# A change to a kernel

A Trainium2 kernel in raw Bass. Each change is traced through the code before it is run; then its result is given, and at the end why.

## The inputs

From the reference program:

~~~python
D_MODEL = 1024
BATCH = 1
SEQ = 256
DEPTH = 2
GROUP_WIDTH = D_MODEL // 2
D_MIX = 3 * GROUP_WIDTH
ATTN_HEADS = 4
ATTN_HEAD_DIM = GROUP_WIDTH // (2 * ATTN_HEADS)
Q_BLOCK = 128
SSD_HEAD_DIM = 64
SSD_HEADS = GROUP_WIDTH // SSD_HEAD_DIM
SSD_GROUPS = 2
SSD_STATE = 128
SSD_CONV = 4
SSD_CHUNK = 128
SSD_XBC = GROUP_WIDTH + 2 * SSD_GROUPS * SSD_STATE
SC_WIDTH = GROUP_WIDTH
SC_CONV = 3
D_FF = 2816
N_EXPERTS = 8
TOP_K = 2
D_FF_EXPERT = 3584
MOE_BLOCK = 256
EPS = 1e-6
QK_WIDTH = ATTN_HEADS * 2 * ATTN_HEAD_DIM
IN_WIDTHS = (QK_WIDTH, QK_WIDTH, ATTN_HEADS * 2 * ATTN_HEAD_DIM,
             GROUP_WIDTH, SSD_XBC, SSD_HEADS,
             SC_WIDTH, SC_WIDTH, SC_WIDTH)
IN_COLS = sum(IN_WIDTHS)
IN_SPLITS = tuple(int(v) for v in np.cumsum(IN_WIDTHS)[:-1])
kernel_name = 'hymba_style_diffattn_ssd_shortconv_moe'
~~~

The reference program's inputs, by name, type and shape:

~~~text
x: float32 [1, 256, 1024]
c: float32 [1, 1024]
w_mod: float32 [2, 1024, 6144]
b_mod: float32 [2, 6144]
norm_mix_pre: float32 [2, 1024]
norm_mix_post: float32 [2, 1024]
norm_ffn_pre: float32 [2, 1024]
norm_ffn_post: float32 [2, 1024]
w_in: float32 [2, 1024, 4616]
w_out: float32 [2, 1536, 1024]
lambda_qk: float32 [2, 4, 64]
attn_subln: float32 [2, 128]
ssd_conv_w: float32 [2, 4, 1024]
ssd_conv_b: float32 [2, 1024]
ssd_dt_bias: float32 [2, 8]
ssd_a_log: float32 [2, 8]
ssd_d: float32 [2, 8]
ssd_norm: float32 [2, 512]
sconv_w: float32 [2, 3, 512]
ffn_w1: float32 [1, 1024, 2816]
ffn_w3: float32 [1, 1024, 2816]
ffn_w2: float32 [1, 2816, 1024]
moe_router: float32 [1, 1024, 8]
moe_w1: float32 [1, 8, 1024, 3584]
moe_w3: float32 [1, 8, 1024, 3584]
moe_w2: float32 [1, 8, 3584, 1024]
~~~

## The kernel

This version passes the check below. Parts that the changes do not touch are left out, as marked.

~~~python
import math
from contextlib import ExitStack
import concourse.bass as bass
from concourse import mybir
ALU = mybir.AluOpType
ACT = mybir.ActivationFunctionType
AX = mybir.AxisListType
F32 = mybir.dt.float32
F32R = mybir.dt.float32r
I32 = mybir.dt.int32
U32 = mybir.dt.uint32
P = 128
EPS = 1e-6
NEG = -1e30
D = 1024
SEQ = 256
DEPTH = 2
# ... lines 18 to 20 left out
SH, SP_, SG, SN = 8, 64, 2, 128
# ... lines 22 to 26 left out
KT = D // P
TT = SEQ // P
NM = 6 * KT
# ... lines 30 to 34 left out
RING = 6
# ... lines 36 to 39 left out
NCH = FE // FCH
# ... lines 41 to 48 left out
LOOP_MIN, LOOP_MAX = 1 + NOTHER, 1 + NOTHER + EXTRA
G_SLOTS = (1 + NSMALL) * JOB_SLOTS
NQ = FF // 256
# ... lines 52 to 58 stand in the diff
NOUT = len(OUTS)
TOKEN_MAJOR = ("v", "z")
WOUT_ORDER = [4, 5, 0, 1, 2, 3]
# ... lines 62 to 114 left out
        for (kind, half), n in zip([("w1", 0), ("w1", 1), ("w3", 0), ("w3", 1), ("w2", 0), ("w2", 1)], behind):
# ... lines 116 to 144 left out
GROUP_ACT = steps_at((2, ("y0", 0)),
# ... lines 146 to 151 left out
                     (G_SLOTS, ("next", 0)), (G_SLOTS, ("raw", NSMALL - 1)))
GROUP_DVE = steps_at(*[(AT["S", "w3", c, 1] + lag(c), ("add", c)) for c in CS],
                     *[(s_at(c) + lag(c), ("act", c)) for c in CS], *[(s_at(NCH * j - 1) + 2, ("rows", j)) for j in range(1, NSMALL)],
                     *[(s_at(c) + lag(c) + 1, ("lo", c)) for c in CS],
                     *[(AT["B", "w3", ch, 1] + 2, ("bact", ch)) for ch in BS], *[(b_at(ch) + 2, ("blo", ch)) for ch in BS],
                     *[(AT["B", "w2", ch, 1] + 2, ("bsum", ch)) for ch in BS],
# ... lines 158 to 167 stand in the diff
    def split(l=0):
        if staged[0]:
            staged[0] -= 1
            s.append(("split", l, 0))
    def sums(l, v):
# ... lines 173 to 184 stand in the diff
    split()
    s.append(("modfin", 0, 0))
    for l in range(DEPTH):
        if l:
            s.append(("xn", l, 0))
            s.append(("xnT", l, 0))
        s.append(("norm", l, 0))
# ... lines 192 to 194 left out
                s.append(("mod",) + tiles[j] if name == "tile" else (name, l, j))
# ... lines 196 to 250 left out
                        s.append(("mod",) + tiles[made])
# ... lines 252 to 255 left out
RMS = ["pre_mix", "ssd", "attn", "post_mix", "pre_ffn", "post_ffn"]
# ... lines 257 to 260 left out
def build(nc, x, c, w_mod, b_mod, norm_mix_pre, norm_mix_post, norm_ffn_pre, norm_ffn_post,
# ... lines 262 to 266 left out
    def out_slot(l, i):
        kind, half = OUTS[i]
        if kind in TOKEN_MAJOR:
            return k_rows(w_in[l], half * 4, 4, OFF[kind], 512)
        return k_rows(w_in[l], 0, KT, OFF[kind] + 256 * half, 256)
    def mod_tile(l, i):
        return k_rows(w_mod[l], KT // PARTS * (i % PARTS), KT // PARTS, D * (i // PARTS), D)
    SCHED = schedule()
    of_step = {"out": out_slot,
               "wout": lambda l, n: k_rows(w_out[l], 2 * WOUT_ORDER[n], 2, 0, D),
               "up": lambda l, q: k_rows(ffn_w1[0], 0, KT, q * 256, 256),
               "gate": lambda l, q: k_rows(ffn_w3[0], 0, KT, q * 256, 256),
               "down": lambda l, q: k_rows(ffn_w2[0], 2 * q, 2, 0, D)}
    staged_src = [of_step[name](l, i) for name, l, i in SCHED if name in of_step]
# ... lines 281 to 302 stand in the diff
            JOB += [("w1", _ch, 0), ("w1", _ch, 1), ("w3", _ch, 0), ("w3", _ch, 1)]
        if _ch:
            JOB += [("w2", _ch - 1, 0), ("w2", _ch - 1, 1)]
    assert len(JOB) == JOB_SLOTS and JOB_SLOTS % RING == 0 and JOB_SLOTS % JSTAGES == 0
# ... lines 307 to 316 left out
    with ExitStack() as ctx:
        def sb(name, shape, dt=F32, stack=ctx):
            return stack.enter_context(nc.sbuf_tensor(name, shape, dt))
        def sem(name):
            return ctx.enter_context(nc.semaphore(name))
# ... lines 322 to 325 left out
        x_tok = sb("x_tok", [P, TT, D])
        xn = sb("xn", [P, TT, D])
        with ExitStack() as dense_in:
            h_hi = sb("h_hi", [P, KT, SEQ], F32R, dense_in)
            h_lo = sb("h_lo", [P, KT, SEQ], F32R, dense_in)
# ... lines 331 to 341 left out
        modc = sb("modc", [P, DEPTH, NM])
        acol = sb("acol", [P, DEPTH, 2, KT])
# ... lines 344 to 346 left out
        c_act = sb("c_act", [P, KT])
# ... lines 348 to 371 left out
        rstd = sb("rstd", [P, DEPTH * len(RMS), 8])
# ... lines 373 to 375 left out
        hT = qk
# ... lines 377 to 379 left out
        PADU = SCONV - 1
# ... lines 381 to 465 left out
        ps = ctx.enter_context(nc.psum_tensor("ps", [P, 8, 512], F32))
        def pair(b):
            return ps[:, b:b + 2, :].rearrange("p b n -> p (b n)")
        def mod_bank(l, v):
            if (l, v) == LATE:
                return 6
            return 3 if l and v < FINS[1, 0][1] else 2
        mod_order = [(l, i) for name, l, i in SCHED if name == "modcol"]
        assert mod_order == [(l, i) for l in range(DEPTH) for i in range(12)]
        mod_tiles = [(l, i) for name, l, i in SCHED if name == "mod"]
        def whole_vector(n):
# ... lines 477 to 487 stand in the diff
        UPB, GATEB, TPB, YB = 0, 1, 2, 4
        XB, IDXB = [3, 6], 7
# ... lines 490 to 492 left out
        def ahead_landed(job):
            return 0 if isinstance(job, int) else job * (16 * JOB_SLOTS // RING) + 16 * G_SLOTS // RING
# ... lines 495 to 503 left out
        landed = [sem(f"weights_landed{i}") for i in range(RING)]
        hi_ready = sem("hi_ready")
        lo_ready = sem("lo_ready")
        st_used = sem("st_used")
        c_landed = sem("c_landed")
        macc_ready = sem("macc_ready")
        mcol_done = sem("mcol_done")
        pe_mod_done = sem("pe_mod_done")
        x_landed = sem("x_landed")
        par_landed = sem("par_landed")
        wdt_landed = [sem("wdt_landed%d" % l) for l in range(DEPTH)]
# ... lines 515 to 521 left out
        lam_s = sem("lam_s")
        lam_e = sem("lam_e")
        mod_ready = sem("mod_ready")
# ... lines 525 to 536 stand in the diff
        proj_out = sem("proj_out")
        conv_acc = sem("conv_acc")
        conv_done = sem("conv_done")
        dt_mm = sem("dt_mm")
# ... lines 541 to 630 left out
        ROW_BMOD = 8
        GAIN = {"pre_mix": 0, "post_mix": 16, "pre_ffn": 32, "post_ffn": 48}
        ROW_CW = 64
        ROW_CB, ROW_SW, ROW_SN, ROW_AS = 0, 16, 40, 48
        DT_BIAS, A_LOG, D_SKIP = range(3)
        NOUT_Z = OUTS.index(("z", 1)) + 1
        NOUT_V = OUTS.index(("v", 1)) + 1
        NOUT_GB = OUTS.index(("gb", 1)) + 1
# ... lines 639 to 650 stand in the diff
                for i, (kind, ch, half) in enumerate(JOB):
                    s = (NS + i) % RING
                    sp.wait_ge(st_used, ahead(job) + (ND + i - RING + 1))
                    src = job_source(e, kind, ch, half)
                    sp.dma_start(ring[:, s, :].rearrange("p (a b) -> p a b", a=src.shape[1]),
                                 src).then_inc(landed[s], 16)
            load_expert(0, 0)
            sp.wait_ge(routed, 1)
            big, *smalls = [sp.value_load(ejob[0:1, i:i + 1], min_val=0, max_val=NE - 1) for i in range(1, 2 + NSMALL)]
            for g, (who, kind, ch, half) in enumerate(GROUP):
                s = (GN + g) % RING
                sp.wait_ge(st_used, GD + g - RING + 1)
                src = job_source(big if who == "B" else smalls[ch // NCH], kind, ch % NCH, half)
                sp.dma_start(ring[:, s, :].rearrange("p (a b) -> p a b", a=src.shape[1]),
                             src).then_inc(landed[s], 16)
# ... lines 666 to 669 left out
            for t in range(TT):
                sp.wait_ge(x_ready, TT * (2 * DEPTH - 1) + t + 1)
                sp.dma_start(out.rearrange("b (t p) d -> p (b t) d", p=P)[:, t, :], x_tok[:, t, :]).then_inc(stored, 16)
            sp.wait_ge(stored, 16 * TT)
        @block.gpsimd
        def _(pool):
# ... lines 676 to 696 left out
            def serve_rms(l, name, n):
# ... lines 698 to 701 left out
                nc.gpsimd.tensor_tensor(rstd[:, r, 0:n], msq[:, r, 0:n], neghalf[:, 0:n],
                                        ALU.pow).then_inc(rstd_ready, 1)
            def serve_blocks(l, name):
                r = rq(l, name)
                for t in range(TT):
# ... lines 707 to 709 left out
                    nc.gpsimd.tensor_tensor(rstd[:, r, t:t + 1], msq[:, r, t:t + 1], neghalf[:, 0:1],
                                            ALU.pow).then_inc(xr_ready, 1)
# ... lines 712 to 769 left out
        def _(act):
# ... lines 771 to 783 left out
            for tile, row, src in loads:
                act.dma_start(praw[row:row + src.shape[0], tile, :], src).then_inc(par_landed, 16)
# ... lines 786 to 795 left out
            nc.scalar.copy(mask_r[:], maskT[:]).then_inc(keep_ready, 1)
# ... lines 797 to 806 left out
            def copy_projection(l, i):
                kind, half = OUTS[i]
                if kind in TOKEN_MAJOR and not half:
                    return
                act.wait_ge(st_used, through("out", l, i))
                if kind == "v":
                    nc.scalar.copy(v_tok[:], ps[:, 0:TT, :]).then_inc(proj_out, 2)
# ... lines 814 to 818 left out
                dst = {"xbc": convT, "q": qT, "k": kT, "gc": gcT, "gb": gbT, "u": uT[:, :, PADU:]}[kind][:, two, :]
                nc.scalar.copy(dst, ps[:, i % 2, :].rearrange("p (j n) -> p j n", j=2)).then_inc(proj_out, 1)
            n_split = 0
            n_mix = 0
            for name, l, i in SCHED:
                if name == "split":
                    n, k = stream_of[n_split], n_split
                    act.wait_ge(landed[n % RING], 16 * (n // RING + 1))
                    if k >= STAGES:
                        act.wait_ge(st_used, k - STAGES + 1)
                    nc.scalar.copy(st_hi[k % STAGES][:], ring[:, n % RING, :]).then_inc(hi_ready, 1)
# ... lines 830 to 837 left out
                elif name == "xn":
                    for t in range(TT):
                        if l or i:
                            act.wait_ge(x_ready, TT * (2 * l + i - 1) + t + 1)
                        elif t == 0:
                            act.wait_ge(x_landed, 16)
# ... lines 844 to 851 stand in the diff
                    act.wait_ge(conv_acc, 4 * l + i + 1)
                    nc.scalar.activation(convT[:, 2 * i:2 * i + 2, :], cacc[:], ACT.Silu).then_inc(conv_done, 1)
# ... lines 854 to 867 left out
                elif name == "dec_exp":
                    act.wait_ge(row_done, 2 * l + i + 1)
                    for h in range(SH):
                        last = nc.scalar.activation(decay[:, h, :], pair(4)[:, h * P:(h + 1) * P], ACT.Exp,
                                                    bias=nacum[:, i, h:h + 1])
                    last.then_inc(dec_ready, 1)
                elif name == "y":
                    if i == 0:
                        act.wait_ge(y_done, 2 * l + 1)
                        nc.scalar.copy(prev[:], ps[:, 5, :]).then_inc(state_ready, 1)
# ... lines 878 to 881 left out
                elif name == "sconv_split":
                    act.wait_ge(sconv_ready, 2 * l + i + 1)
                    nc.scalar.copy(sc_hi[:, 2 * i:2 * i + 2, :], gbT[:, 2 * i:2 * i + 2, :]).then_inc(mixh_ready, 1)
                elif name == "exp":
                    n = P * (i % TT + 1)
                    act.wait_ge(sm_ready, NU * l + i + 1)
                    for m in range(2):
                        nc.scalar.activation(e_sb[:, i % 2, m, 0:n], s_sb[:, i % 2, m, 0:n], ACT.Exp,
                                             bias=nb[:, i % 2, m:m + 1], scale=-1.0,
                                             accum_out=es[:, i % 2, m:m + 1])
                    nc.scalar.drain().then_inc(e_ready, 1)
                elif name == "pt_out":
                    n = P * (i % TT + 1)
                    act.wait_ge(pt_done, NU * l + i + 1)
                    nc.scalar.copy(ptT[:, i % 2, 0:n], ps[:, 7, 0:n]).then_inc(pt_ready, 1)
# ... lines 897 to 907 left out
                elif name == "attmix":
                    act.wait_ge(attT, l + 1)
                    for t in range(TT):
                        nc.scalar.activation(att_hi[:, :, t * P:(t + 1) * P],
                                             ps[:, 6 + t, :].rearrange("p (h n) -> p h n", h=HEADS),
                                             ACT.Identity, scale=subc[:, l:l + 1]).then_inc(mixh_ready, 1)
                elif name == "ssdT":
                    act.wait_ge(ssdT, l + 1)
                    for j in range(4):
                        last = nc.scalar.activation(h_hi[:, 4 + j, :], pair(4)[:, j * SEQ:(j + 1) * SEQ], ACT.Identity,
                                                    scale=col(2, ROW_SN + 4 * l + j))
# ... lines 919 to 974 left out
            def expert(job, first):
                def split(i):
# ... lines 977 to 1017 left out
            for g in range(G_SLOTS):
# ... lines 1019 to 1023 left out
                for step, c in GROUP_ACT.get(g, ()):
                    if step == "y0":
                        act.wait_ge(st_used, GD)
                        act.wait_ge(y_free, 1)
                        nc.scalar.copy(y_e[:], pair(YB)).then_inc(ye_out, 1)
                    elif step == "s1":
                        act.wait_ge(st_used, GD + AT["S", "w1", c, 1] + 1)
                        if c:
                            act.wait_ge(s_t1, c)
                        nc.scalar.copy(s_up, ps[:, SUP, :]).then_inc(s_out, 1)
                    elif step == "s3":
                        act.wait_ge(st_used, GD + AT["S", "w3", c, 1] + 1)
                        if c:
                            act.wait_ge(s_tp, c)
                        nc.scalar.copy(s_gate, ps[:, SGATE, :]).then_inc(s_out, 1)
# ... lines 1039 to 1041 left out
                    elif step == "hi":
                        act.wait_ge(s_ac, c + 1)
                        if c:
                            act.wait_ge(st_used, GD + AT["S", "w2", c - 1, 1] + 1)
                        nc.scalar.copy(sa[:, :, 0:SMALL], s_act.rearrange("p (k n) -> p k n", n=SMALL)).then_inc(s_th, 1)
                    elif step == "rows":
                        gathered_small(5 + c, SUP)
                    elif step == "raw":
                        act.wait_ge(st_used, GD + sum_at(c) + 1)
                        if c:
                            act.wait_ge(ssum_done, c)
                        nc.scalar.copy(s_raw, pair(YB)).then_inc(sraw_ready, 1)
                    elif step == "sum":
# ... lines 1055 to 1057 left out
                        nc.scalar.copy(s_sum[0:SMALL, :], pair(YB)[0:SMALL, :]).then_inc(ssum_out, 1)
                    elif step == "bsilu":
                        act.wait_ge(st_used, GD + AT["B", "w1", c, 1] + 1)
# ... lines 1061 to 1064 left out
                    elif step == "bhi":
                        if c:
                            act.wait_ge(st_used, GD + AT["B", "w2", c - 1, 1] + 1)
                        for t in range(TT):
                            act.wait_ge(b_tp, TT * c + t + 1)
                            nc.scalar.copy(a_hi[:, t], ps[:, t, :].rearrange("p (k n) -> p k n", k=4)).then_inc(b_th, 1)
# ... lines 1071 to 1075 left out
            act.wait_ge(st_used, n_jobs * JOB_SLOTS + (G_SLOTS + ND))
            nc.scalar.copy(y_e[:, 0:512], ps[:, YB, :]).then_inc(ye_half, 1)
            act.wait_ge(sT_done, 1)
            nc.scalar.copy(selT[:].rearrange("p t n -> p (t n)"), ps[:, IDXB, 0:TT * P]).then_inc(sT_ready, 1)
# ... lines 1080 to 1083 left out
        def _(dve):
# ... lines 1085 to 1087 left out
            def heads(a):
                return a.rearrange("p (h n) -> p h n", h=SH)
            def raw(a):
                return a.bitcast(F32)
            def norm(l, s):
                n = 2 * l + s
                split_too = (l, s) != (1, 1)
                for g in range(5):
                    if g < 4:
                        dve.wait_ge(xnT_ready, 4 * n + g + 1)
                        for j in range(2):
                            kt = 2 * g + j
                            nc.vector.tensor_scalar(hT[:, kt, :], ps[:, norm_bank(l, s, g), j * SEQ:(j + 1) * SEQ],
                                                    acol[:, l, s, kt:kt + 1], modc[:, l, 3 * KT * s + kt:3 * KT * s + kt + 1],
                                                    ALU.mult, ALU.add)
                        nc.vector.drain().then_inc(hT_ready, 1)
                    if g and split_too:
                        k = slice(2 * g - 2, 2 * g)
                        dve.wait_ge(hh_ready, 4 * n + g)
                        nc.vector.tensor_tensor(h_lo[:, k, :], hT[:, k, :], raw(h_hi[:, k, :]), ALU.subtract).then_inc(hl_ready, 1)
            def normalised(l, s):
                name = ("pre_mix", "pre_ffn")[s]
                r = rq(l, name)
                for t in range(TT):
                    dve.wait_ge(xr_ready, block_of(l, name, t))
                    nc.vector.tensor_scalar(xn[:, t, :], x_tok[:, t, :], rstd[:, r, t:t + 1], None, ALU.mult)
                    nc.vector.drain().then_inc(xn_ready, 1)
            def gated(t, part, gate):
                nc.vector.tensor_tensor(xn[:, t, :], part, gate[:], ALU.mult)
                nc.vector.drain()
            def added(l, name, t):
                dve.wait_ge(xr_ready, block_of(l, name, t))
                nc.vector.scalar_tensor_tensor(out=x_tok[:, t, :], in0=xn[:, t, :], scalar=rstd[:, rq(l, name), t:t + 1],
                                               in1=x_tok[:, t, :], op0=ALU.mult, op1=ALU.add)
# ... lines 1122 to 1131 left out
            for name, l, i in SCHED:
                if name == "split":
                    n, k = stream_of[n_split], n_split
                    dve.wait_ge(hi_ready, k + 1)
                    if k >= STAGES:
                        dve.wait_ge(st_used, k - STAGES + 1)
                    nc.vector.tensor_tensor(ring_lo[:, n % RING, :], ring[:, n % RING, :], raw(st_hi[k % STAGES][:]),
                                            ALU.subtract).then_inc(lo_ready, 1)
                    n_split += 1
                elif name == "mod":
                    n = stream_of_mod[n_macc]
                    vector = 6 * l + i // PARTS
                    dve.wait_ge(landed[n % RING], 16 * (n // RING + 1))
                    if i % PARTS == 0 and vector >= 2:
# ... lines 1146 to 1154 stand in the diff
                        else:
                            nc.vector.tensor_scalar(acc, w[:, k, :], c_act[:, kt:kt + 1], None, ALU.mult)
                    nc.vector.drain().then_inc(macc_ready, 1)
                    n_macc += 1
                elif name == "modfin":
# ... lines 1160 to 1162 left out
                    bias = modc[:, 0, a:b] if (l, i) == (0, 0) else cols(0, ROW_BMOD + NM * l + a, b - a)
# ... lines 1164 to 1173 left out
                    nc.vector.drain().then_inc(mod_ready, 1)
                elif name == "xn":
                    normalised(l, i)
                elif name == "norm":
                    norm(l, i)
                elif name == "params":
# ... lines 1180 to 1187 stand in the diff
                    nc.vector.drain()
                    nc.vector.tensor_reduce(lams[:], lamp[:], AX.X, ALU.add).then_inc(lam_s, 1)
                    dve.wait_ge(lam_e, 1)
                    nc.vector.tensor_tensor(nlam[:], lame[:, :, 1], lame[:, :, 0], ALU.subtract)
                    nc.vector.drain()
                    for ll in range(DEPTH):
# ... lines 1194 to 1215 left out
                elif name == "dt_sp":
                    dve.wait_ge(dt_mm, l + 1)
                    bias = small[:, DT_BIAS, SH * l:SH * (l + 1)].unsqueeze(1).to_broadcast([P, TT, SH])
# ... lines 1219 to 1555 left out
            def expert(job, first):
                def split(i):
# ... lines 1558 to 1608 left out
            for g in range(G_SLOTS):
# ... lines 1610 to 1614 left out
                for step, c in GROUP_DVE.get(g, ()):
# ... lines 1616 to 1640 left out
                    elif step == "blo":
                        for t in range(TT):
                            dve.wait_ge(b_th, TT * c + t + 1)
                            nc.vector.tensor_tensor(a_lo[:, t], ps[:, t, :].rearrange("p (k n) -> p k n", k=4),
                                                    raw(a_hi[:, t]), ALU.subtract).then_inc(b_tl, 1)
                    elif step == "bsum":
                        for n_half, t in enumerate(half_order(c)):
                            if n_half == 0:
                                dve.wait_ge(b_done, c + 1)
                            else:
                                dve.wait_ge(st_used, GD + AT["B", "w2", c, 1] + 1)
# ... lines 1652 to 1676 left out
            dve.wait_ge(st_used, n_jobs * JOB_SLOTS + (G_SLOTS + ND))
# ... lines 1678 to 1683 left out
            dve.wait_ge(grow_ready, 2 * DEPTH)
# ... lines 1685 to 1690 left out
        def _(pe):
            used = [0]
            def weights(l, name, i):
# ... lines 1694 to 1696 left out
                a = staged_src[k].shape[1]
                return [s.rearrange("p (a b) -> p a b", a=a)
                        for s in (st_hi[k % STAGES][:], ring_lo[:, stream_of[k] % RING, :])]
            mm = nc.tensor.matmul
            def product(dst, left, right, start, stop):
                (lh, ll), (rh, rl) = left, right
# ... lines 1703 to 1708 stand in the diff
                s = slice(t * P, (t + 1) * P)
                if tile < 4:
                    return att_hi[:, tile, s], att_lo[:, tile, s]
                if tile >= 8:
                    return sc_hi[:, tile - 8, s], sc_lo[:, tile - 8, s]
                return h_hi[:, tile, s], h_lo[:, tile, s]
# ... lines 1715 to 1717 left out
            def keep_busy(bank, n):
                for _ in range(n):
                    mm(ps[:, bank, :], ident_r[:], mask_r[:].unsqueeze(1).to_broadcast([P, 4, P]), start=True, stop=True)
            n_pemod = 0
            for name, l, i in SCHED:
                if name == "pemod":
                    n = stream_of_pe[n_pemod]
                    n_pemod += 1
                    pe.wait_ge(c_ready, 1)
                    pe.wait_ge(landed[n % RING], 16 * (n // RING + 1))
# ... lines 1728 to 1737 stand in the diff
                    if (l, i) == (0, 2 * FINS[0, 1][0]):
                        pe.wait_ge(mod_ready, 1)
                    if (l, i) == (0, 2 * FINS[0, 3][0]):
# ... lines 1741 to 1743 left out
                    pe.wait_ge(macc_ready, whole_vector(6 * l + v))
# ... lines 1745 to 1753 left out
                elif name == "xnT":
# ... lines 1755 to 1757 left out
                    elif l:
                        pe.wait_ge(grow_ready, 2)
                    for t in range(TT):
# ... lines 1761 to 1767 stand in the diff
                                kt = 2 * g + j
                                last = nc.tensor.transpose(
                                    ps[:, norm_bank(l, i, g), j * SEQ + t * P:j * SEQ + (t + 1) * P],
                                    xn[:, t, kt * P:(kt + 1) * P], ident[:])
                            if t == TT - 1:
                                last.then_inc(xnT_ready, 1)
                elif name == "norm":
                    n = 2 * l + i
# ... lines 1776 to 1782 stand in the diff
                    if kind in TOKEN_MAJOR:
                        if half == 0 and n:
                            pe.wait_ge(proj_out, n)
                        wh, wl = weights(l, name, i)
                        for t in range(TT):
                            for k in range(4):
                                kt = 4 * half + k
                                s = slice(t * P, (t + 1) * P)
                                last = product(ps[:, t, :], (h_hi[:, kt, s], h_lo[:, kt, s]), (wh[:, k, :], wl[:, k, :]),
                                               kt == 0, kt == KT - 1)
                        last.then_inc(st_used, 1)
                    else:
                        if n >= 2:
# ... lines 1796 to 1805 stand in the diff
                elif name == "dt":
                    pe.wait_ge(wdt_landed[l], 16)
                    for t in range(TT):
                        for k in range(KT):
                            last = mm(ps[:, SSDB, DTC + SH * t:DTC + SH * (t + 1)], hT[:, k, t * P:(t + 1) * P], wdt[:, l, k, :],
                                      start=(k == 0), stop=(k == KT - 1))
                    last.then_inc(dt_mm, 1)
                elif name == "cum":
# ... lines 1814 to 1816 left out
                    mm(ps[:, SSDB, ALC:ALC + SH], ones[:], dA[:, 0, :], start=True, stop=True).then_inc(cum_done, 1)
# ... lines 1818 to 1897 left out
                elif name == "grow":
                    if i == 0:
                        pe.wait_ge(mod_ready, FIN_AT[(0, 1) if l == 0 else (1, 0)])
                        pe.wait_ge(mixl_ready, 4 * l + 4)
                    elif l == 0:
                        pe.wait_ge(mod_ready, FIN_AT[0, 3])
                        pe.wait_ge(f_ac, NQ)
                    else:
                        pe.wait_ge(mod_ready, FIN_AT[1, 1])
# ... lines 1907 to 1910 left out
                elif name == "wout":
                    r = WOUT_ORDER[i]
                    if i == 0:
                        pe.wait_ge(mod_ready, FIN_AT[l, 1])
                        pe.wait_ge(mt_ready, 2 * l + 2)
                    pe.wait_ge(mixl_ready, 4 * l + MIX_STEP[i])
                    wh, wl = weights(l, name, i)
# ... lines 1918 to 1926 left out
                    last.then_inc(st_used, 1)
                elif name in ("up", "gate"):
                    b = 0 if name == "up" else 1
                    if i:
# ... lines 1931 to 1940 stand in the diff
                elif name == "down":
                    wh, wl = weights(l, name, i)
                    pe.wait_ge(f_l, i + 1)
                    for t, k in blocks_last(i == NQ - 1):
                        for half in range(2):
                            s, ts = slice(half * 512, (half + 1) * 512), slice(t * P, (t + 1) * P)
                            last = product(ps[:, 4 + 2 * t + half, :], (f_hi[:, i % 2, k, ts], f_lo[:, i % 2, k, ts]),
                                           (wh[:, k, s], wl[:, k, s]), i == 0 and k == 0, i == NQ - 1 and k == 1)
                        if i == NQ - 1 and (t, k) == (0, 1):
                            last.then_inc(y_first, 1)
                    last.then_inc(st_used, 1)
            pe.wait_ge(wrt_landed, 16)
            for k in range(KT):
                if k % 2 == 0:
                    pe.wait_ge(hT_ready, 4 * (2 * DEPTH - 1) + k // 2 + 1)
                for t in range(TT):
                    last = mm(ps[:, LGB + t, 0:NE], hT[:, k, t * P:(t + 1) * P], wrt[:, k, :],
                              start=(k == 0), stop=(k == KT - 1))
            last.then_inc(lg_done, 1)
            for g in range(4):
                if g >= 2:
                    pe.wait_ge(htok_h, g - 1)
                for k in range(4):
                    last = nc.tensor.transpose(ps[:, 4 + g % 2, k * P:(k + 1) * P],
                                               hT[:, (g % 2) * 4 + k, (g // 2) * P:(g // 2 + 1) * P], ident[:])
# ... lines 1966 to 1971 left out
            mm(ps[:, RB, 32:40], ones[:], msk[:, 1, :], start=False, stop=True).then_inc(pos_done, 1)
# ... lines 1973 to 1983 left out
            def gather_big(j):
                for g in range(2):
                    for k in range(4):
                        kt = 4 * g + k
# ... lines 1988 to 1991 left out
            def gather(job, banks=XB):
                pe.wait_ge(xg_landed, job * 16)
                for g in range(2):
                    for k in range(4):
                        kt = 4 * g + k
# ... lines 1997 to 2000 left out
            for g in range(2):
                for k in range(4):
                    kt = 4 * g + k
# ... lines 2004 to 2012 left out
            def expert(job, first=False):
# ... lines 2014 to 2028 left out
                for ch in range(NCH + 1):
                    if ch < NCH:
                        for b, kind in ((UPB, "w1"), (GATEB, "w3")):
                            if ch:
                                pe.wait_ge(m_sl if b == UPB else m_ac, job * NCH + ch)
                            for kh in range(2):
                                (wh, wl), parts = job_weights(kind)
                                for k in range(4):
                                    if k % 2 == 0:
                                        pe.wait_ge(lo_ready, parts[k // 2])
                                    kt = 4 * kh + k
# ... lines 2040 to 2073 left out
            for g, (who, kind, c, h) in enumerate(GROUP):
# ... lines 2075 to 2078 left out
                wh, wl = [s.rearrange("p (a b) -> p a b", a=a)
                          for s in (jst_hi[g % JSTAGES][:], ring_lo[:, (GN + g) % RING, :])]
                if who == "B" and kind != "w2":
                    if c and h == 0:
                        pe.wait_ge(b_out, TT * c)
                    for t, (x_hi, x_lo) in enumerate(((xe_hi, xe_lo), (xb_hi, xb_lo))):
                        for k in range(4):
                            if t == 0 and k % 2 == 0:
                                pe.wait_ge(lo_ready, parts[k // 2])
                            kt = 4 * h + k
# ... lines 2089 to 2103 left out
                elif kind != "w2":
# ... lines 2105 to 2116 left out
                    for k in range(4):
                        if k % 2 == 0:
                            pe.wait_ge(lo_ready, parts[k // 2])
                        kt = 4 * h + k
# ... lines 2121 to 2186 left out
def kernel(**inputs):
# ... lines 2188 to 2193 left out
    for name in _INS:
        a = _np.ascontiguousarray(inputs[name])
        arrays[f"in_{name}_dram"] = a
        args.append(nc.dram_tensor(f"in_{name}_dram", a.shape, _mybir.dt.from_np(a.dtype), kind="ExternalInput").ap())
    for i, (shape, dtype) in enumerate(_OUTS):
        dt = _mybir.dt.from_np(_np.dtype(dtype))
        args.append(nc.dram_tensor(f"out_{i}_dram", shape, dt, kind="ExternalOutput").ap())
# ... lines 2201 to 2203 left out
~~~

## The check

Each version is built for the chip and then run in the instruction-level simulator with its race detector on. The run must end, and the outputs must be finite and agree with the reference within bounds. A version can fail by a data race, a semaphore race, a deadlock, NaN or inf, wrong values, a read of memory that it has not written, or a refusal by the build. The simulator fills memory that was never written with NaN and refuses most reads of bytes that still belong to an earlier tile.

## Change 1, to the kernel above

~~~diff
--- before.py
+++ after.py
@@ -52,7 +52,7 @@
 PARTS = 4
 NMOD = 6 * PARTS
 FIRST_MOD = 2 * PARTS
-PE_MODS = (1, 4)
+PE_MODS = {1: (0, 1), 4: (0,)}
 OUTS = [("xbc", 0), ("xbc", 1), ("xbc", 2), ("xbc", 3), ("q", 0), ("k", 0), ("v", 0), ("v", 1),
         ("q", 1), ("k", 1), ("gc", 0), ("u", 0), ("gb", 0), ("gc", 1), ("u", 1), ("gb", 1),
         ("z", 0), ("z", 1)]
@@ -158,10 +158,12 @@
                      (14, ("gates", 0)), (50, ("back", 0)),
                      (s_at(PLACES_C - 2) + 2, ("select", 0)), (AT["S", "w3", PLACES_C + 1, 0], ("places", 0)),
                      (G_SLOTS, ("next", 0)))
-def by_pe(l, i):
-    return l == 0 and i in PE_MODS
+def pe_rows(l, i):
+    return PE_MODS.get(i, ()) if l == 0 else ()
+def dve_rows(l, i):
+    return [k for k in range(KT // PARTS) if k not in pe_rows(l, i)]
 def starts(l, i):
-    return not any(not by_pe(l, m) for m in range(i - i % PARTS, i))
+    return not any(dve_rows(l, m) for m in range(i - i % PARTS, i))
 def schedule():
     s = []
     staged = [DEPTH * (NOUT + len(WOUT_ORDER)) + 3 * NQ]
@@ -173,12 +175,18 @@
         s.extend([("modcol", l, 2 * v), ("modcol", l, 2 * v + 1)])
     def mods(l, a, b):
         for i in range(a, b):
-            s.append(("pemod" if by_pe(l, i) else "mod", l, i))
-    mods(0, 0, PARTS)
+            if pe_rows(l, i):
+                s.append(("pemod", l, i))
+            if dve_rows(l, i):
+                s.append(("mod", l, i))
+    mods(0, 0, PARTS - 1)
+    s.append(("params", 0, 0))
+    mods(0, PARTS - 1, PARTS)
     s.append(("xn", 0, 0))
+    mods(0, PARTS, PARTS + 1)
     sums(0, 0)
-    mods(0, PARTS, FIRST_MOD - 1)
-    s.append(("params", 0, 0))
+    mods(0, PARTS + 1, FIRST_MOD - 1)
+    s.append(("pebias", 0, 0))
     mods(0, FIRST_MOD - 1, FIRST_MOD)
     s.append(("xnT", 0, 0))
     sums(0, 1)
@@ -281,22 +289,19 @@
     ND = len(staged_src)
     staged_at = {step: k for k, step in enumerate(one for one in SCHED if one[0] in of_step)}
     stream = []
-    n_mod = n_pe = n_st = 0
+    stream_of, stream_of_mod, stream_of_pe = [], [], []
     for name, l, i in SCHED:
-        if name == "mod":
-            stream.append(("mod", n_mod, mod_tile(l, i)))
-            n_mod += 1
-        elif name == "pemod":
-            stream.append(("pemod", n_pe, mod_tile(l, i)))
-            n_pe += 1
+        if name in ("mod", "pemod"):
+            if name == "pemod" or not pe_rows(l, i):
+                stream.append([mod_tile(l, i), None, None])
+            (stream_of_pe if name == "pemod" else stream_of_mod).append(len(stream) - 1)
+            stream[-1][1 if name == "mod" else 2] = len(stream_of_pe if name == "pemod" else stream_of_mod)
         elif name == "split":
-            stream.append(("split", n_st, staged_src[n_st]))
-            n_st += 1
+            stream.append([staged_src[len(stream_of)], None, None])
+            stream_of.append(len(stream) - 1)
     NS = len(stream)
-    stream_of = [n for n, (kind, _, _) in enumerate(stream) if kind == "split"]
-    stream_of_mod = [n for n, (kind, _, _) in enumerate(stream) if kind == "mod"]
-    stream_of_pe = [n for n, (kind, _, _) in enumerate(stream) if kind == "pemod"]
-    assert n_st == ND and all(kind == "split" for kind, _, _ in stream[-RING:])
+    used_by = {n: k + 1 for k, n in enumerate(stream_of)}
+    assert len(stream_of) == ND and all(n in used_by for n in range(NS - RING, NS))
     JOB = []
     for _ch in range(NCH + 1):
         if _ch < NCH:
@@ -477,11 +482,11 @@
             l, v = n // 6, n % 6
             return 1 + max(k for k, (ll, i) in enumerate(mod_tiles) if (ll, i // PARTS) == (l, v))
         FIN_AT = {fin: n + 1 for n, fin in enumerate((l, i) for name, l, i in SCHED if name == "modfin")}
-        PEMOD = 2 * NM
+        PEB = 1
         SSDB = 3
         DTC, ACC, ALC, CBC = 0, 16, 32, 256
         def norm_bank(l, s, g):
-            return (0, 1, 4, 5)[g] if (l, s) == (1, 0) else 4 + g
+            return (1, 2, 4, 5)[g] if (l, s) == (1, 0) else 4 + g
         def grow_bank(l, i):
             return 4 if i == 0 else 6 if l else 0
         LGB, RB = 2, 3
@@ -525,12 +530,12 @@
         grow_done = sem("grow_done")
         grow_ready = sem("grow_ready")
         xs_ready = sem("xs_ready")
-        xr_ready = sem("xr_ready")
         y_first = sem("y_first")
         ss_ready = sem("ss_ready")
-        rstd_ready = sem("rstd_ready")
         xn_ready = sem("xn_ready")
         xnT_ready = sem("xnT_ready")
+        xr_ready = sem("xr_ready")
+        rstd_ready = sem("rstd_ready")
         hT_ready = sem("hT_ready")
         hh_ready = sem("hh_ready")
         hl_ready = sem("hl_ready")
@@ -639,12 +644,17 @@
         @block.sync
         def _(sp):
             sp.dma_start(c_raw[:], c.rearrange("b (t p) -> p (b t)", p=P), allow_slow_non_contiguous=True).then_inc(c_landed, 16)
-            for n, (_, _, src) in enumerate(stream):
+            for n, (src, _, _) in enumerate(stream):
                 if n == 3:
                     sp.dma_start(x_tok[:], x.rearrange("b (t p) d -> p (b t) d", p=P)).then_inc(x_landed, 16)
                 if n >= RING:
-                    kind, i, _ = stream[n - RING]
-                    sp.wait_ge({"mod": macc_ready, "pemod": pe_mod_done, "split": st_used}[kind], i + 1)
+                    _, by_dve, by_tensor = stream[n - RING]
+                    if n - RING in used_by:
+                        sp.wait_ge(st_used, used_by[n - RING])
+                    if by_dve:
+                        sp.wait_ge(macc_ready, by_dve)
+                    if by_tensor:
+                        sp.wait_ge(pe_mod_done, by_tensor)
                 sp.dma_start(ring[:, n % RING, :].rearrange("p (a b) -> p a b", a=src.shape[1]),
                              src).then_inc(landed[n % RING], 16)
             def load_expert(job, e):
@@ -844,8 +854,14 @@
                         square_block(l, ("pre_mix", "pre_ffn")[i], t, x_tok[:, t, :])
                 elif name == "norm":
                     for g in range(4 if (l, i) != (1, 1) else 0):
-                        act.wait_ge(hT_ready, 4 * (2 * l + i) + g + 1)
-                        nc.scalar.copy(h_hi[:, 2 * g:2 * g + 2, :], hT[:, 2 * g:2 * g + 2, :]).then_inc(hh_ready, 1)
+                        act.wait_ge(xnT_ready, 4 * (2 * l + i) + g + 1)
+                        act.wait_ge(mod_ready, FIN_AT[(l, 0) if i == 0 else (l, 2)])
+                        for j in range(2):
+                            kt = 2 * g + j
+                            last = nc.scalar.activation(h_hi[:, kt, :], ps[:, norm_bank(l, i, g), j * SEQ:(j + 1) * SEQ], ACT.Identity,
+                                                        scale=acol[:, l, i, kt:kt + 1],
+                                                        bias=modc[:, l, 3 * KT * i + kt:3 * KT * i + kt + 1])
+                        last.then_inc(hh_ready, 1)
                 elif name == "out":
                     copy_projection(l, i)
                 elif name == "conv_out":
@@ -1146,9 +1162,9 @@
                         dve.wait_ge(mcol_done, 2 * (vector - 1))
                     w = ring[:, n % RING, :].rearrange("p (k n) -> p k n", k=KT // PARTS)
                     acc = macc[vector % 2][:]
-                    for k in range(KT // PARTS):
+                    for k in dve_rows(l, i):
                         kt = KT // PARTS * (i % PARTS) + k
-                        if k or not starts(l, i):
+                        if k != dve_rows(l, i)[0] or not starts(l, i):
                             nc.vector.drain()
                             nc.vector.scalar_tensor_tensor(out=acc, in0=w[:, k, :], scalar=c_act[:, kt:kt + 1], in1=acc,
                                                            op0=ALU.mult, op1=ALU.add)
@@ -1180,8 +1196,9 @@
                     dve.wait_ge(parT, 1)
                     nc.vector.tensor_copy(pcol[:], ps[:, SSDB, 0:3 * P])
                     nc.vector.drain().then_inc(pars, 1)
+                elif name == "pebias":
                     dve.wait_ge(pe_mod_done, len(PE_MODS))
-                    nc.vector.tensor_tensor(modc[:, 0, 0:2 * KT], ps[:, mod_bank(0, 0), PEMOD:PEMOD + 2 * KT],
+                    nc.vector.tensor_tensor(modc[:, 0, 0:2 * KT], ps[:, PEB, 0:2 * KT],
                                             cols(0, ROW_BMOD, 2 * KT), ALU.add)
                 elif name == "lam":
                     nc.vector.tensor_tensor(lamp[:], lamq[:, :, 0::2, :], lamq[:, :, 1::2, :], ALU.mult)
@@ -1703,6 +1720,16 @@
                 mm(dst, lh, rh, start=start, stop=False)
                 mm(dst, lh, rl, start=False, stop=False)
                 return mm(dst, ll, rh, start=False, stop=stop)
+            def first_product(n, dst, wh, wl):
+                for k in range(KT):
+                    if k % 2 == 0:
+                        pe.wait_ge(hh_ready, 4 * n + k // 2 + 1)
+                    mm(dst, wh[:, k, 0:P], h_hi[:, k, :], start=(k == 0), stop=False)
+                    mm(dst, wl[:, k, 0:P], h_hi[:, k, :], start=False, stop=False)
+                for k in range(KT):
+                    if k % 2 == 0:
+                        pe.wait_ge(hl_ready, 4 * n + k // 2 + 1)
+                    mm(dst, wh[:, k, 0:P], h_lo[:, k, :], start=False, stop=(k == KT - 1))
             pe.wait_ge(consts, 1)
             pe.wait_ge(zeroed, 1)
             def mix_parts(tile, t):
@@ -1728,10 +1755,10 @@
                     w = ring[:, n % RING, :].rearrange("p (k n) -> p k n", k=KT // PARTS)
                     o = KT * (i // PARTS)
                     for j in range(KT):
-                        for k in range(KT // PARTS):
+                        for k in pe_rows(l, i):
                             kt = KT // PARTS * (i % PARTS) + k
-                            last = mm(ps[:, mod_bank(l, i // PARTS), PEMOD + o + j:PEMOD + o + j + 1], w[:, k, j * P:(j + 1) * P],
-                                      c_act[:, kt:kt + 1], start=(k == 0), stop=(k == KT // PARTS - 1))
+                            last = mm(ps[:, PEB, o + j:o + j + 1], w[:, k, j * P:(j + 1) * P],
+                                      c_act[:, kt:kt + 1], start=(k == pe_rows(l, i)[0]), stop=(k == pe_rows(l, i)[-1]))
                     last.then_inc(pe_mod_done, 1)
                 elif name == "modcol":
                     v = i // 2
@@ -1761,7 +1788,7 @@
                         if n:
                             if n == 2:
                                 pe.wait_ge(mod_ready, FIN_AT[1, 0])
-                            keep_busy(2 if n == 2 else 0 if t else 7, 4 if t else 18)
+                            keep_busy(0 if t or n == 2 else 7, 4 if t else 18)
                         pe.wait_ge(xn_ready, TT * n + t + 1)
                         for g in range(4):
                             for j in range(2):
@@ -1776,7 +1803,7 @@
                     if n == 0:
                         pe.wait_ge(keep_ready, 1)
                     if n < 3:
-                        keep_busy(2 if n == 2 else 1, (12, 6, 6)[n])
+                        keep_busy(0 if n == 2 else 1, (4, 2, 2)[n])
                 elif name == "out":
                     kind, half = OUTS[i]
                     n = NOUT * l + i
@@ -1796,10 +1823,11 @@
                             pe.wait_ge(proj_out, n - 1)
                         wh, wl = weights(l, name, i)
                         for j in range(2):
+                            if i == 0 and j == 0:
+                                first_product(2 * l, ps[:, 0, 0:SEQ], wh, wl)
+                                continue
                             s = slice(j * P, (j + 1) * P)
                             for k in range(KT):
-                                if i == 0 and j == 0 and k % 2 == 0:
-                                    pe.wait_ge(hl_ready, 4 * 2 * l + k // 2 + 1)
                                 last = product(ps[:, i % 2, j * SEQ:(j + 1) * SEQ], (wh[:, k, s], wl[:, k, s]),
                                                (h_hi[:, k, :], h_lo[:, k, :]), k == 0, k == KT - 1)
                         last.then_inc(st_used, 1)
@@ -1931,10 +1959,11 @@
                         pe.wait_ge(f_ac if b else f_sl, i)
                     wh, wl = weights(l, name, i)
                     for j in range(2):
+                        if i == 0 and b == 0 and j == 0:
+                            first_product(2 * l + 1, ps[:, 0, 0:SEQ], wh, wl)
+                            continue
                         s = slice(j * P, (j + 1) * P)
                         for k in range(KT):
-                            if i == 0 and b == 0 and j == 0 and k % 2 == 0:
-                                pe.wait_ge(hl_ready, 4 * (2 * l + 1) + k // 2 + 1)
                             last = product(ps[:, b, j * SEQ:(j + 1) * SEQ], (wh[:, k, s], wl[:, k, s]),
                                            (h_hi[:, k, :], h_lo[:, k, :]), k == 0, k == KT - 1)
                     last.then_inc(st_used, 1)
~~~

### Trace

1. Hunks in order.
 - `PE_MODS` becomes a dict: tile 1 rows 0 and 1, tile 4 row 0.
 - `pe_rows`, `dve_rows` and `starts` replace `by_pe`.
 - `mods` can emit both `pemod` and `mod` for a tile. `params` moves before tile 3, tile 4 before `sums(0, 0)`, and `pebias` is a new step.
 - `stream` entries become `[src, by_dve, by_tensor]`, and `used_by` is added.
 - `PEB = 1` (bank 1) replaces the `PEMOD` columns. `norm_bank(1,0,·)` becomes 1, 2, 4, 5.
 - Two semaphore declarations move.
 - SP ring waits are rewritten.
 - ACT `norm` reads PSUM, `acol` and `modc` instead of `hT`.
 - DVE `mod` loops over `dve_rows`, and the bias add moves to `pebias`.
 - `first_product` is added and used in `out` and `up`.
 - PE `pemod` loops over `pe_rows`.
 - `keep_busy` banks and counts change.

2. Row coverage. KT // PARTS = 2 rows per tile. Vector 0 has tiles 0 to 3: DVE takes kt 0, 1, 4 to 7, and PE takes kt 2, 3. Vector 1 has tiles 4 to 7: PE takes kt 0, and DVE takes kt 1 to 7. At tile 4, `dve_rows` is [1] and `starts(0,4)` is true because its range is empty, so k=1 takes the initialising `tensor_scalar`. At tile 5, `dve_rows(0,4)` is non-empty, so `starts` is false and it accumulates. At tile 2, tile 0 makes `starts` false. Each row is counted once.

3. Stream. Tiles 0, 1, 2, 3 give n = 0 to 3. For tile 4, `pemod` appends n=4; the following `mod` appends nothing because `pe_rows` is non-empty, and it writes index 1 of `stream[-1]`, still n=4. The entry is [src, 4, 2]: mods 0, 2, 3, 4 make the fourth, and pemods 1, 4 the second. At n=10 SP waits `macc_ready` 4 and `pe_mod_done` 2 before refilling slot 4. At n=6 it waits `macc_ready` 1; at n=7 `pe_mod_done` 1. A split waits `st_used` k+1. Both readers of a shared slot are covered.

4. `whole_vector`. `mod_tiles` begins (0,0), (0,2), (0,3), (0,4), (0,5), (0,6), (0,7). Vector 0 gives 3 and vector 1 gives 7, which match the increments on `macc_ready`.

5. Start-up order and deadlock. DVE runs mod 0, mod 2, params, mod 3, xn, mod 4, mod 5, mod 6, pebias, mod 7. PE runs pemod 1, params, pemod 4, modcol 0 and 1 (wait 3), xnT, modcol 2 and 3 (wait 7). DVE's `parT` wait needs only PE up to params; `pebias` needs pemod 4, which waits `c_ready` and `landed`. `xn_ready` comes from a DVE step before `pebias`. No cycle appears in the printed waits. PE's own params lines are left out.

6. Bank 1 under `PEB`. Tile 1 writes columns 0 to 7, with start on k=0 and stop on k=1 per column. Tile 4 writes columns 8 to 15, each with start and stop both true. Do these starts destroy the earlier columns? The Trainium skill's PSUM page says `first_mm` clears bits and leaves data, and no earlier column accumulates again. `len(PE_MODS)` is 2, so `pe_mod_done` 2 covers both.
 Can PE overwrite bank 1 while `pebias` reads it? The next printed writer is `keep_busy(1, ...)` in `norm` n=0. Before it, PE passes modcol 2 of `sums(0, 1)`, waiting `macc_ready` 7. That increment is on the drain of mod 7, after `pebias` on DVE. xnT n=0 uses banks 4 to 7. The question closes.

7. Bias visibility. `pcol` is written and drained in `params` before `pebias` reads `cols(...)`. The add into `modc` has no drain of its own, but mod 7 is not a start, so `nc.vector.drain()` runs before its first product, and modfin (0,0) comes later.

8. ACT norm inputs. `xnT_ready` 4n+g+1 is incremented on the last transpose of group g at t = TT-1, so both column halves of that bank are complete. `mod_ready` at FIN (0,0) follows a drain in modfin. The code filling `acol` is left out, as is FINS; the key (0,2) is needed for norm (0,1), while (1,2) is never evaluated since that loop is `range(0)`. Scale and bias are [P,1] fp32 SBUF operands, the input is PSUM and the output is F32R SBUF, in the style of the ssdT activation. The operands are legal.

9. Old contents of `h_hi`. ACT no longer waits `hT_ready`. Can it overwrite `h_hi` while PE still reads it? At n=1, wout reads the mix tiles on PE before xnT; matmuls complete in program order, so `xnT_ready` covers them. DVE reads of old `h_hi` precede `mixl_ready`, which PE awaited in wout. At n=2 the last reads are layer 0's up and gate, also before xnT on PE.

10. Does `hT`, aliased to `qk`, lose an ordering? ACT writes q and k after `st_used` of later outs. PE awaited all four `hl_ready` in out 0, and each follows DVE's write of hT and its subtraction. For dt's reads of hT the ordering was never made by the removed wait, since that wait precedes dt.

11. Low part. DVE computes hT with its own multiply and add, then `h_lo = hT - raw(h_hi)` after `hh_ready` 4n+g. Even if ACT's fused rounding differs from DVE's, the subtraction absorbs the difference. The values hold.

12. `first_product`. For k = 0, 2, 4, 6 it waits `hh_ready` 4n+1 to 4n+4, then the same for `hl_ready`. Terms are wh·h_hi, wl·h_hi and wh·h_lo, the same three as `product`. Start occurs at the first and stop at the last. j=1 then starts at columns 256 on; j=0 is finished, so the cleared bits do no harm. `last` is set by j=1. For up, n = 1 with l = 0.
 It writes bank 0 before DVE has read every group. n=0 and n=1 read banks 4 to 7; n=2 reads 1, 2, 4, 5. Bank 0 is therefore free of readers, which is what the new `norm_bank` provides. Out 1 writes bank 1 only after `hl_ready` 12.

13. Bank 2 and bank 0 at n=2. The old code overwrote bank 2 with `keep_busy(2, ...)` after `FIN_AT[1, 0]`; the xnT transposes come behind the same wait, so no live mod sum can sit there. The reads end before out (1,0) finishes; whether a modcol lies between norm and that out is left out. Bank 0 was grow (0,1)'s, and `grow_ready` 2 is awaited before `keep_busy(0, ...)`. Up's bank 0 was awaited by grow through `f_ac`.

14. ACT and DVE reading one bank together. Both start on `xnT_ready` 4n+g+1 with nothing ordering the two reads of `norm_bank(l, s, g)`. The PSUM page states that a ScalarE read beside a VectorE read of one bank and quadrant raises a collision on silicon. The race in the check concerns accesses that nothing orders; two reads leave no value undefined, and no printed line shows whether the simulator counts a read pair as a bank conflict. This remains an exposure of the change.

15. Weighing. Counts, slots, banks and both new product orders close. The riskiest access for values is the early write of bank 0 by `first_product`, closed by `(1, 2, 4, 5)[g]`. The residual risk is step 14's paired reads, followed by the unseen modcol placement. The forecast is a pass, with a bank conflict as the alternative.

Verdict before the run: it passes the check (chance of passing: 73 in 100).

### Result

The version failed with a data race.

~~~text
PsumBankConflict: PSUM bank conflict (core 0): DVE READ(ps) and the earlier Activation READ(ps) both use PSUM bank 4, partitions 0-31, and nothing orders them: the earlier instruction is Activation instruction #25 and engine DVE is only synchronized with Activation instructions through #20.
Prior Instruction I-1922 : ACT Activation out=[dt.float32r@h_hi_set+256:[[2048, 128], [1, 256]]] in=[dt.float32@ps_set+2304:[[4096, 128], [1, 256]], dt.float32@modc_set+1:[[96, 128], [1, 1]], dt.float32@acol_set+1:[[32, 128], [1, 1]], 0] func=ActivationFunctionType.Identity  update:S[hh_ready]++1
Current Instruction I-4552 : DVE TensorScalarPtr wait:S[xnT_ready]>=1 out=[dt.float32@qk_set:[[2048, 128], [1, 256]]] in=[dt.float32@ps_set+2048:[[4096, 128], [1, 256]], dt.float32@acol_set:[[32, 128], [1, 1]], dt.float32@modc_set:[[96, 128], [1, 1]]] op0=AluOpType.mult reverse0=False op1=AluOpType.add reverse1=False apply_transpose=False is_tensor_scalar_addr=False is_scalar_tensor_tensor=False is_tensor_tensor_scan=False negate_second_output=False 
~~~

## Trying a fix

Step 14 found this fault. The message's Activation read `ps_set+2304`, the j=1 half of bank 4, and the DVE read `ps_set+2048` both follow `xnT_ready` 1, while DVE knows Activation only through #20. Each shared group needs an order; DVE after `hh_ready` keeps the early high part.

~~~diff
--- before.py
+++ after.py
@@ -1112,4 +1112,6 @@
                     if g < 4:
                         dve.wait_ge(xnT_ready, 4 * n + g + 1)
+                        if split_too:
+                            dve.wait_ge(hh_ready, 4 * n + g + 1)
                         for j in range(2):
                             kt = 2 * g + j
~~~

ACT increments `hh_ready` on its last read of group g, so DVE's reads of that bank now follow it for n = 0, 1 and 2; while ACT takes the next group, the banks differ. At (1, 1) ACT reads nothing and the wait is skipped. ACT's norm loop no longer waits for `hT_ready`, so no cycle appears, provided each `mod_ready` count precedes the norm. The left-out bank users at n=2 are the remaining risk. Chance of passing: 82 in 100.

The patched version passed the check.

The run confirms that ordering each shared bank's DVE read behind ACT's clears the conflict, and that the added wait neither deadlocks nor exposes another reported fault; it was not run on a chip. This cures the fault. It gives up the overlap of both engines on one group, but ACT's `h_hi` straight from PSUM stays. The later `dve.wait_ge(hh_ready, 4 * n + g)` is now redundant.

## Why change 1 failed

The deciding rule stands in the result and in the Trainium skill's PSUM page: two engines on one bank and quadrant need ordering, reads included, and disjoint columns do not help. Before the change, ACT waited `hT_ready` and copied `hT` from SBUF, so only DVE read the bank.

A chip would be harmed if the reads overlap, which their common release makes likely (not run): the page reports `PSUM_COLLISION`, status 1004 and mostly wrong data.

The trace in hindsight. Step 14 had the exact pair and the page's collision rule, then set it aside: "two reads leave no value undefined, and no printed line shows whether the simulator counts a read pair as a bank conflict". The first half is false. The same PSUM page says colliding readers mostly get wrong data and includes ScalarE reads beside VectorE reads. The second half was an open doubt that the forecast resolved towards a pass; the result shows that the check reports an unordered read pair.

Step 15 inherited the error by calling it a residual risk. Step 8 checked that the inputs were ready and the operands legal, and step 11 the values only; neither asked about simultaneous access.

The counts in steps 2 to 4 and the `hl_ready` 12 in step 12 recount correctly. The modcol placement of step 13 was a doubt, not a shown fault, and the patched version passed with that placement untouched.

To carry over. When a change gives a PSUM bank a second engine as reader or writer, as here where ScalarE reads the bank in place of an SBUF copy that VectorE made from it, look for what orders the two engines' accesses to that bank and quadrant. Two accesses by different engines to one bank and quadrant conflict when nothing orders them, even if both are reads and even at disjoint columns. A semaphore count that releases both does not order them against each other.
